# A trunk of S5 layer, attention and two routed expert layers

A Trainium2 kernel in Tile, and a series of changes to it. Each change is traced through the code, then its result is given.

The kernel carries 256 tokens of width 1024 in the SBUF tile `h` through an S5 layer, an expert layer, an attention layer and a second expert layer. Weight blocks of [128, 2048] are loaded by `fetch` on `nc.sync` into tiles of tag `w`; `block` returns a prefetched block or loads one, and `grow` and `shrink` change which pools supply the slots. An expert layer runs `NQ` = 8 rounds of four experts: `place` and `gather` collect up to `CAP` = 32 tokens per expert into an `xg` tile, `first` and `second` apply the weights, and `scatter` sums all rounds in four `acc` banks of PSUM. Tokens beyond `CAP` are handled by the conditional block in `overflow`. Tile derives the semaphores and gives out the slots, so a tile that finds no free slot waits until an earlier tile of its tag has had its last use.

## The kernel

This version passes the check below. Parts that the changes do not touch are left out, as marked.

~~~python
import math
from contextlib import ExitStack
from types import SimpleNamespace
import concourse.bass as bass
import concourse.tile as tile
from concourse import mybir
from concourse._compat import with_exitstack
from concourse.masks import make_identity
F32 = mybir.dt.float32
F32R = mybir.dt.float32r
BF = mybir.dt.bfloat16
I32 = mybir.dt.int32
AF = mybir.ActivationFunctionType
OP = mybir.AluOpType
AX = mybir.AxisListType.X
PSUM = bass.MemoryType.PSUM
D = 1024
T = 256
KD = 8
NE = 32
CAP = 32
NQ = NE // 4
EPS = 1e-6
BIG = 1e30
MAGIC = 12582912.0
LN2_HI = 0.693145751953125
LN2_LO = 1.4286067653e-06
C_C, C_LNG, C_KVG, C_ADAB, C_FB = 0, 8, 40, 48, 136
C_KG, C_QG = 137, 138
C_RB, C_LRE, C_LIM, C_LDT, C_GB, C_S5D, C_N = 140, 212, 244, 276, 308, 340, 356
@with_exitstack
def trunk(ctx: ExitStack, tc: tile.TileContext, A, out, ring=12, ring2=4, ring3=5, ring4=3, ring5=4, lpb=2, TK=2):
    nc = tc.nc
    V, S, G, PE = nc.vector, nc.scalar, nc.gpsimd, nc.tensor
    ENGINES = {e.engine for e in (V, S, G, PE)}
    const = ctx.enter_context(tc.tile_pool(name="const", bufs=1))
    small = ctx.enter_context(tc.tile_pool(name="small", bufs=2))
    wpool = ctx.enter_context(tc.tile_pool(name="ring", bufs=ring))
    slots = [wpool] * ring
    turn_ = [0]
    psum = ctx.enter_context(tc.tile_pool(name="psum", bufs=1, space=PSUM))
    def acc_tile():
        return psum.tile([128, 512], F32, tag="acc", name="acc", bufs=4)
    def mm_tile():
        return psum.tile([128, 512], F32, tag="mm", name="mm", bufs=4)
    ahead, later = [], []
    def new_slot():
        turn_[0] = (turn_[0] + 1) % len(slots)
        return slots[turn_[0]].tile([128, 2048], F32, tag="w", name="w")
    def fetch(src):
        t = new_slot()
        nc.sync.dma_start(t, src)
        return t
    def block(name, *idx):
        for i, (b, t) in enumerate(ahead):
            if b == (name, idx):
                del ahead[i]
                return t
        if (name, idx) in later:
            later.remove((name, idx))
        return fetch(A[name][idx])
    def prefetch(name, *idx):
        ahead.append(((name, idx), fetch(A[name][idx])))
    def set_slots(*pools):
        at = sorted(((j + 0.5) / n, i) for i, (_, n) in enumerate(pools) for j in range(n))
        slots[:] = [pools[i][0] for _, i in at]
    def grow(es, name, n, side="left"):
        pool = es.enter_context(tc.tile_pool(name=name, bufs=n, side=side))
        extra.append((pool, n))
        set_slots((wpool, ring), *extra)
    extra = []
    def shrink():
        extra.clear()
        set_slots((wpool, ring))
    cols = const.tile([128, C_N], F32, name="cols")
    nc.scalar.dma_start(cols, A["cols"])
    h = const.tile([128, 2, D], F32, name="h")
    nc.scalar.dma_start(h, A["x"].rearrange("(i p) d -> p i d", p=128))
    smallw = const.tile([128, KD, 88], F32, name="smallw")
    ident = const.tile([128, 128], F32, name="ident")
    make_identity(nc, ident)
    tri = const.tile([128, 128], F32, name="tri")
    trib = const.tile([128, 128], BF, name="trib")
    onesb = const.tile([128, 128], BF, name="onesb")
    V.memset(onesb, 1.0)
    ones = const.tile([128, 128], F32, name="ones")
    V.memset(ones, 1.0)
    slot = const.tile([128, CAP], F32, name="slot")
    G.iota(slot, pattern=[[1, CAP]], base=1, channel_multiplier=0, allow_small_or_imprecise_dtypes=True)
    desc = const.tile([128, NE], F32, name="desc")
    G.iota(desc, pattern=[[-1, NE]], base=NE, channel_multiplier=0, allow_small_or_imprecise_dtypes=True)
    nhalf = const.tile([128, 16], F32, name="nhalf")
    V.memset(nhalf, -0.5)
    hpi = const.tile([128, 1], F32, name="hpi")
    V.memset(hpi, math.pi / 2)
    sc = const.tile([128, KD], F32, name="sc")
    S.activation(sc, cols[:, C_C:C_C + KD], AF.Silu)
    def sc32(k):
        return sc[:, k:k + 1].to_broadcast([128, 32])
    diag = const.tile([128, 32], F32, name="diag")
    for q in range(4):
        r = slice(32 * q, 32 * q + 32)
        G.tensor_copy(diag[r, :], ident[r, r])
    def bands(w):
        return w.rearrange("p (k q i) -> p q k i", q=4, i=32)
    def as_columns(ps, n, dst, bias):
        t = small.tile([128, 512], F32, tag="rows", name="bandsum", bufs=1)
        v = t[:, 0:32 * n].rearrange("p (k i) -> p k i", i=32)
        V.tensor_tensor(v, ps[:, 0:32 * n].rearrange("p (k i) -> p k i", i=32),
                        diag[:, None, :].to_broadcast([128, n, 32]), op=OP.mult)
        V.tensor_reduce(dst, v, axis=AX, op=OP.add)
        V.tensor_tensor(dst, dst, bias, op=OP.add)
    def ada_cols(name, bias, lng, sh, g):
        ps = mm_tile()
        for k in range(KD):
            w = bands(block(name, k))
            for q in range(4):
                PE.matmul(ps[32 * q:32 * q + 32, :], sc32(k), w[:, q], start=k == 0, stop=k == KD - 1)
            if k < KD - 1:
                yield
        m = small.tile([128, 16], F32, tag="mod", name="mod")
        as_columns(ps, 16, m, cols[:, bias:bias + 16])
        V.tensor_copy(sh, m[:, 0:8])
        V.scalar_tensor_tensor(g, m[:, 8:16], 1.0, cols[:, lng:lng + 8], op0=OP.add, op1=OP.mult)
        yield
    pick = const.tile([128, 2, 128], F32, name="pick")
    V.memset(pick, 0.0)
    for q in range(4):
        V.memset(pick[32 * q:32 * q + 1, q % 2, :], 1.0)
    def ada_cols_pe(name, j, put):
        ps = mm_tile()
        for b, w in enumerate([block(name, j, b) for b in range(4)]):
            for kk in range(2):
                for q in range(4):
                    PE.matmul(ps[32 * q:32 * q + 32, 0:256], sc32(2 * b + kk),
                              bands(w[:, 1024 * kk:1024 * kk + 1024])[:, q],
                              start=b + kk == 0, stop=b == 3 and kk == 1)
        put(ps)
        yield
    def ada_gate_pe(name, j, li, gbc, at_once=False):
        ps = mm_tile() if at_once else acc_tile()
        rows = small.tile([128, 512], F32, tag="rows", name="rows", bufs=1)
        G.memset(rows, 0.0)
        for n in range(2):
            nc.scalar.dma_start(rows[32 * n:32 * n + 1, :], A["gbias"][li, n:n + 1, :])
        for b, w in enumerate([block(name, j, b) for b in range(4)]):
            for q in range(4):
                PE.matmul(ps[32 * q:32 * q + 32, :], sc32(2 * b + q // 2), w[:, 512 * q:512 * q + 512],
                          start=b == 0, stop=b == 3)
            if not at_once:
                yield
        ins = V.tensor_tensor(rows, ps, rows, op=OP.add)
        if not at_once:
            tc.keep_in_program_order(ins)
        yield
        for n in range(2):
            pt = mm_tile()
            PE.matmul(pt, pick[:, n, :], rows, start=True, stop=True)
            S.activation(gbc[:, 512 * n:512 * n + 512], pt, AF.Copy)
    def silu_row(pool):
        o = pool.tile([128, D], F32, name="scr")
        for n in range(2):
            pt = mm_tile()
            for k in range(4):
                PE.matmul(pt[:, 128 * k:128 * k + 128], sc[:, 4 * n + k:4 * n + k + 1].to_broadcast([128, 128]), ident,
                          start=True, stop=True)
            S.activation(o[:, 512 * n:512 * n + 512], pt, AF.Copy)
        return o
    def ada_cols_v(name, j, sc_row, dst, bias, lng=None):
# ... lines 170 to 176 left out
        V.tensor_tensor(dst, dst, cols[:, bias:bias + 8], op=OP.add)
        if lng is not None:
            V.scalar_tensor_tensor(dst, dst, 1.0, cols[:, lng:lng + 8], op0=OP.add, op1=OP.mult)
    def as_shift(bias, sh):
        return lambda ps: as_columns(ps, 8, sh, cols[:, bias:bias + 8])
    def as_gain(bias, lng, g):
        def put(ps):
            as_columns(ps, 8, g, cols[:, bias + 8:bias + 16])
            V.scalar_tensor_tensor(g, g, 1.0, cols[:, lng:lng + 8], op0=OP.add, op1=OP.mult)
        return put
    def run(g, n=99):
        for _ in range(n):
            if next(g, 0) == 0:
                return
    def mod_tiles(name):
        return (const.tile([128, KD], F32, name="sh" + name), const.tile([128, KD], F32, name="g" + name))
    def gate_tile(pool):
        return pool.tile([128, D], F32, tag="gbc", name="gbc", bufs=1)
    def new_ssq():
        return small.tile([128, 2, 2], F32, tag="ssq", name="ssq")
    def square(ssq, i, n):
        S.activation(mm_tile(), h[:, i, 512 * n:512 * n + 512], AF.Square, accum_out=ssq[:, i, n:n + 1])
    def rms(ssq, xs, i):
        ms = small.tile([128, 1], F32, tag="ms", name="ms")
        V.tensor_scalar(ms, ssq[:, i, 0:1], 1.0 / D, EPS, op0=OP.mult, op1=OP.add)
        V.scalar_tensor_tensor(ms, ssq[:, i, 1:2], 1.0 / D, ms, op0=OP.mult, op1=OP.add)
        rstd = small.tile([128, 1], F32, tag="rstd", name="rstd")
        G.tensor_tensor(rstd, ms, nhalf[:, 0:1], op=OP.pow)
        V.tensor_scalar(xs[:, i, :], h[:, i, :], rstd, None, op0=OP.mult)
    def across(xs, kk, pt):
        for k2 in range(2):
            k = 2 * kk + k2
            for i in range(2):
                PE.transpose(pt[:, 256 * k2 + 128 * i:256 * k2 + 128 * i + 128],
                             xs[:, i, 128 * k:128 * k + 128], ident)
        return pt
# ... lines 213 to 223 left out
    def add(src, i, n):
        s = slice(512 * n, 512 * n + 512)
        V.tensor_tensor(h[:, i, s], src, h[:, i, s], op=OP.add)
    def add_gated(src, gbc, i, n, pool, tag="res", bufs=2):
        t = pool.tile([128, 512], F32, tag=tag, name=tag, bufs=bufs)
        V.tensor_tensor(t, src, gbc[:, 512 * n:512 * n + 512], op=OP.mult)
        add(t, i, n)
    def exp_parts(pool, x, shape, both=True):
        def t(n):
            return pool.tile(shape, F32, tag="ex" + n, name="ex" + n, bufs=1)
        n, f, p, e = t("n"), t("f"), t("p"), t("e")
        ei = pool.tile(shape, I32, tag="exi", name="exi", bufs=1)
# ... lines 236 to 249 left out
    def router(l, sh, g):
        sw = smallw[:, :, 16 + 36 * l:52 + 36 * l]
        c36 = small.tile([128, 36], F32, tag="c36", name="c36", bufs=1)
        t = small.tile([128, 512], F32, tag="rows", name="wsh", bufs=1)[:, :36 * KD].rearrange("p (k e) -> p k e", e=36)
        V.tensor_tensor(t, sw, sh[:, :, None].to_broadcast([128, KD, 36]), op=OP.mult)
        V.tensor_reduce(c36, t.rearrange("p k e -> p e k"), axis=AX, op=OP.add)
        pc = mm_tile()
        PE.matmul(pc[:, :36], ones, c36, start=True, stop=True)
        V.tensor_tensor(c36, pc[:, :36], cols[:, C_RB + 36 * l:C_RB + 36 * l + 36], op=OP.add)
        V.tensor_tensor(sw, sw, g[:, :, None].to_broadcast([128, KD, 36]), op=OP.mult)
        return c36
    orders = [[(n, (l, q, j)) for q in range(NQ) for n, m in (("wa", 8), ("wb", 4)) for j in range(m)]
              for l in range(2)]
    def load(l):
        while orders[l] and len(ahead) < len(slots) - 1:
            n, i = orders[l].pop(0)
            prefetch(n, *i)
    def moe(l, sh, g, gbc, c36, slots_):
        es = ExitStack()
        if slots_:
            grow(es, f"ring2{l}", slots_)
        ma = es.enter_context(tc.tile_pool(name=f"moe{l}", bufs=1))
        def rows_tile(n):
            return ma.tile([128, KD, 128], F32, tag="xg", name=n, bufs=2)
        hTs = [rows_tile("hT") for _ in range(2)]
        sw = smallw[:, :, 16 + 36 * l:52 + 36 * l]
        mb = []
        rstd = ma.tile([128, 2], F32, name="rstds")
        def across(i, n):
            pt = mm_tile()
            for k4 in range(4):
                k = 4 * n + k4
                PE.transpose(pt[:, 128 * k4:128 * k4 + 128], h[:, i, 128 * k:128 * k + 128], ident)
            o = hTs[i][:, 4 * n:4 * n + 4, :]
            src = pt.rearrange("p (k t) -> p k t", k=4)
            if i:
                V.tensor_copy(o, src)
            else:
                S.activation(o, src, AF.Copy)
        def norm(ssq):
            ms = small.tile([128, 2], F32, tag="ms2", name="ms2")
            V.tensor_scalar(ms, ssq[:, :, 0], 1.0 / D, EPS, op0=OP.mult, op1=OP.add)
            V.scalar_tensor_tensor(ms, ssq[:, :, 1], 1.0 / D, ms, op0=OP.mult, op1=OP.add)
            G.tensor_tensor(rstd, ms, nhalf[:, 0:2], op=OP.pow)
        def t2(n, w):
            return ma.tile([128, 2, w], F32, name=n)
# ... lines 296 to 299 left out
        selb = ma.tile([128, 2, NE], BF, name="selb")
        pls = []
        def logits(i, n):
            if not pls:
                pls.append(acc_tile())
            for k in range(4 * n, 4 * n + 4):
                PE.matmul(pls[0][:, 64 * i:64 * i + 36], hTs[i][:, k, :], sw[:, k],
                          start=k == 0 and i == 0, stop=k == KD - 1, skip_group_check=True)
# ... lines 308 to 311 left out
            def rank_first(x, w, mx):
                V.tensor_reduce(mx[:, i], x, axis=AX, op=OP.max)
                yield
                V.scalar_tensor_tensor(cand[:, i, 0:w], x, mx[:, i], desc[:, NE - w:], op0=OP.is_equal, op1=OP.mult)
                yield
                V.tensor_reduce(top[:, i], cand[:, i, 0:w], axis=AX, op=OP.max)
                yield
# ... lines 319 to 335 left out
        def weigh():
# ... lines 337 to 344 left out
            PE.matmul(pr[:, 64:96], onesb, selb[:, 0, :], start=True, stop=False)
            PE.matmul(pr[:, 64:96], onesb, selb[:, 1, :], start=False, stop=True)
            V.scalar_tensor_tensor(rk.rearrange("p i e -> p (i e)"), pr[:, 0:64], 1.0,
                                   selb.rearrange("p i e -> p (i e)"), op0=OP.add, op1=OP.mult)
            most = ma.tile([128, 1], F32, name="most")
            mosti = ma.tile([128, 1], I32, name="mosti")
# ... lines 351 to 353 left out
        def gate_values():
# ... lines 355 to 358 left out
            for i in range(2):
                V.tensor_scalar(gates[:, i], o1[:, i], w1[:, i], None, op0=OP.mult)
                V.scalar_tensor_tensor(gates[:, i], o2[:, i], e2[:, i], gates[:, i], op0=OP.mult, op1=OP.add)
        scs, xgs, Ps, acc = {}, {}, {}, []
        shp = [128, 4, CAP]
        def place(q):
            P = mb[0].tile([128, 2, 4, CAP], F32, tag="P", name="P", bufs=1)
            Pr = mb[0].tile([128, 2, 4, CAP], F32, tag="Pr", name="Pr", bufs=1)
            e = slice(4 * q, 4 * q + 4)
            for i in range(2):
                V.tensor_tensor(P[:, i], slot[:, None, :].to_broadcast(shp), rk[:, i, e, None].to_broadcast(shp),
                                op=OP.is_equal)
                V.tensor_scalar(Pr[:, i], P[:, i], rstd[:, i:i + 1], None, op0=OP.mult)
            Ps[q] = P, Pr
        def gather(q):
            Pr = Ps[q][1]
            xg = xgs[q] = rows_tile("xg")
            for n in range(2):
                px = mm_tile()
                for c4 in range(4):
                    c = 4 * n + c4
                    for i in range(2):
                        PE.matmul(px[:, 128 * c4:128 * c4 + 128], h[:, i, 128 * c:128 * c + 128],
                                  Pr[:, i].rearrange("p a b -> p (a b)"), start=i == 0, stop=i == 1)
                for c4 in range(4):
                    c = 4 * n + c4
                    src = px[:, 128 * c4:128 * c4 + 128]
                    if c4 % 2:
                        V.tensor_scalar(xg[:, c], src, g[:, c:c + 1], sh[:, c:c + 1], op0=OP.mult, op1=OP.add)
                    else:
                        S.activation(xg[:, c], src, AF.Identity, bias=sh[:, c:c + 1], scale=g[:, c:c + 1])
        def spread(q):
            P = Ps.pop(q)[0]
            e = slice(4 * q, 4 * q + 4)
            pS = mm_tile()
            for i in range(2):
                V.tensor_tensor(P[:, i], P[:, i], gates[:, i, e, None].to_broadcast(shp), op=OP.mult)
                PE.transpose(pS[:, 128 * i:128 * i + 128], P[:, i].rearrange("p a b -> p (a b)"), ident)
            Sc = scs[q] = mb[0].tile([128, T], F32, tag="Sc", name="Sc", bufs=2)
            V.tensor_copy(Sc, pS[:, :T])
        def turned(a):
            pa = mm_tile()
            for f in range(2):
                PE.transpose(pa[:, 128 * f:128 * f + 128], a[:, 128 * f:128 * f + 128], ident)
            aT = mb[0].tile([128, 256], F32, tag="aT", name="aT", bufs=2)
            V.tensor_copy(aT, pa[:, 0:256])
            return aT
        def first(q, between):
# ... lines 407 to 415 left out
            a = mb[0].tile([128, 256], F32, tag="a", name="a", bufs=2)
            S.activation(a, ph[:, 0:256], AF.Silu)
            V.tensor_tensor(a, a, ph[:, 256:512], op=OP.mult)
            return a
        def second(q, aT, y, n):
            py = mm_tile()
            for f in range(2):
                w = block("wb", l, q, 2 * n + f)
                for s in range(4):
                    PE.matmul(py[32 * s:32 * s + 32, :], aT[:, 128 * f + 32 * s:128 * f + 32 * s + 32],
                              w[:, 512 * s:512 * s + 512], start=f == 0, stop=f == 1)
            c = slice(512 * n, 512 * n + 512)
            V.tensor_tensor(y[:, c], py, gbc[:, c], op=OP.mult)
        def scatter(q, y, n, done=None):
            for i in range(2):
                PE.matmul(acc[i][n], scs[q][:, 128 * i:128 * i + 128], y[:, 512 * n:512 * n + 512],
                          start=q == 0, stop=q == NQ - 1, skip_group_check=True)
                if done:
                    done(i, n, acc[i][n])
        def overflow(rv):
            with tc.If(rv > CAP):
                gov = t2("gov", NE)
                V.tensor_scalar(gov, rk, float(CAP) + 0.5, None, op0=OP.is_gt)
                V.tensor_tensor(gov, gov, gates, op=OP.mult)
                hnT = [mb[0].tile([128, KD, 128], F32, tag="y", name="hnT", bufs=2) for _ in range(2)]
                for i in range(2):
                    x = mb[0].tile([128, 256], F32, tag="aT", name="dr", bufs=2)[:, 0:128]
                    V.tensor_scalar(x, ident, rstd[:, i:i + 1], None, op0=OP.mult)
                    for kk in range(2):
                        pt = mm_tile()
                        for k4 in range(4):
                            k = 4 * kk + k4
                            o = pt[:, 128 * k4:128 * k4 + 128]
                            PE.matmul(o, h[:, i, 128 * k:128 * k + 128], x, start=True, stop=True)
                            V.tensor_scalar(hnT[i][:, k, :], o, g[:, k:k + 1], sh[:, k:k + 1],
                                            op0=OP.mult, op1=OP.add)
                with tc.For_i(0, NQ, 1) as q:
                    gcol = t2("gcol", 4)
                    nc.sync.dma_start(gcol, gov.rearrange("p i (q s) -> p i q s", s=4)[:, :, bass.ds(q, 1), :]
                                      .rearrange("p i o s -> p i (o s)"))
                    for s in range(4):
                        c = slice(512 * s, 512 * s + 512)
                        def part(name, j):
                            w = new_slot()[:, 0:1024].rearrange("p (k n) -> p k n", k=2)
                            nc.sync.dma_start(w, A[name][l, bass.ds(q, 1), 2 * j:2 * j + 2, :, c]
                                              .rearrange("o k p n -> p (o k) n"))
                            return w
                        ph = [mm_tile() for _ in range(2)]
                        for kp in range(4):
                            w = part("wa", kp)
                            for i in range(2):
                                for kk in range(2):
                                    PE.matmul(ph[i], hnT[i][:, 2 * kp + kk, :], w[:, kk],
                                              start=kp + kk == 0, stop=kp == 3 and kk == 1)
                        aTs = []
                        for i in range(2):
                            a = mb[0].tile([128, 256], F32, tag="a", name="oa", bufs=2)
                            S.activation(a, ph[i][:, 0:256], AF.Silu)
                            V.scalar_tensor_tensor(a, a, gcol[:, i, s:s + 1], ph[i][:, 256:512],
                                                   op0=OP.mult, op1=OP.mult)
                            aTs.append(turned(a))
                        for n in range(2):
                            w = part("wb", n)
                            py = [mm_tile() for _ in range(2)]
                            for f in range(2):
                                for i in range(2):
                                    PE.matmul(py[i], aTs[i][:, 128 * f:128 * f + 128], w[:, f],
                                              start=f == 0, stop=f == 1)
                            for i in range(2):
                                for c2 in range(2):
                                    r = slice(256 * c2, 256 * c2 + 256)
                                    t = mb[0].tile([128, 256], F32, tag="aT", name="ot", bufs=2)
                                    V.tensor_tensor(t, py[i][:, r], gbc[:, 512 * n + 256 * c2:512 * n + 256 * c2 + 256],
                                                    op=OP.mult)
                                    PE.matmul(acc[i][n][:, r], ident, t, start=False, stop=False,
                                              skip_group_check=True)
        def start(gated, ssq, fill, after):
            with tc.manual_schedule(engines=ENGINES):
                steps = [gated(i) for i in range(2)]
                for st in steps:
                    next(st)
                for i, st in enumerate(steps):
                    next(st)
                    across(i, 1)
                    square(ssq, i, 1)
                    logits(i, 1)
                after()
                mb.append(es.enter_context(tc.tile_pool(name=f"moeb{l}", bufs=1, side="right")))
                norm(ssq)
                step(fill, 4)
                for _ in zip(*[route_tile(pls[0], i) for i in range(2)]):
                    pass
                mosti = weigh()
                place(0)
                gather(0)
                gate_values()
            load(l)
            return mosti
        def experts(mosti, fill, done, tail=()):
            y = None
            for q in range(NQ):
                last = q == NQ - 1
                work = {}
                if q == NQ // 2:
                    scatter(q - 1, y, 1)
                    overflow(nc.values_load(mosti[0:1, 0:1], min_val=0, max_val=T))
                elif q:
                    work[1] = lambda y=y: scatter(q - 1, y, 1)
                a = first(q, work)
                if q == 0:
                    step(fill, 99)
                    acc[:] = [[acc_tile() for _ in range(2)] for _ in range(2)]
                spread(q)
                if not last:
                    place(q + 1)
                    gather(q + 1)
                aT = turned(a)
                y = mb[0].tile([128, D], F32, tag="y", name="y", bufs=2)
                second(q, aT, y, 0)
                if last:
                    scatter(q, y, 0, done)
                second(q, aT, y, 1)
                if last:
                    scatter(q, y, 1, done)
                else:
                    scatter(q, y, 0)
            if l == 0:
                shrink()
            step(list(tail), 99)
            es.close()
        return SimpleNamespace(across=across, logits=logits, start=start, experts=experts)
    sh00, g00 = mod_tiles("00")
# ... lines 548 to 553 left out
    def step(work, n=1):
        for _ in range(n):
            while work and next(work[0], 0) == 0:
                work.pop(0)
    t32 = [128, 32]
    uy = ExitStack()
    yp = uy.enter_context(tc.tile_pool(name="uy", bufs=1, side="right"))
    gb00 = gate_tile(yp)
    uT = yp.tile([128, 8, T], F32, name="uT")
    s5 = ExitStack()
    sp = s5.enter_context(tc.tile_pool(name="s5", bufs=1))
    hnT = sp.tile([128, KD, T], F32, name="hnT")
    braw = sp.tile([128, 2, 32, 32], F32, name="braw")
    craw = sp.tile([128, 2, 32, 32], F32, name="craw")
    hp = ExitStack()
    hpool = hp.enter_context(tc.tile_pool(name="hn0", bufs=1))
    for k in range(KD):
        prefetch("ada00s", k)
    for k in range(ring - KD if ring > KD else 0):
        prefetch("win", k)
    jmp = hpool.tile([128, 128], F32, name="jmp")
    G.iota(jmp, pattern=[[1, 128]], base=0, channel_multiplier=-1, allow_small_or_imprecise_dtypes=True)
    def st(n):
        return sp.tile(t32, F32, name=n)
# ... lines 578 to 580 left out
    def turn(x):
        V.tensor_scalar(rnd, x, MAGIC, -MAGIC, op0=OP.add, op1=OP.add)
        V.tensor_tensor(x, x, rnd, op=OP.subtract)
    TWO_PI = 2 * math.pi * (1 - 1e-7)
# ... lines 585 to 593 left out
    cosT = sp.tile([128, 32, 64], F32, name="cosT")
    sinT = sp.tile([128, 32, 64], F32, name="sinT")
    tix = sp.tile([128, 64], F32, name="tix")
# ... lines 597 to 622 left out
    xs = hpool.tile([128, 2, D], F32, name="xs")
# ... lines 624 to 627 left out
    kre = sp.tile([128, 2, 32], F32, name="kre")
    kim = sp.tile([128, 2, 32], F32, name="kim")
# ... lines 630 to 658 left out
    half = sp.tile([128, 2], F32, name="half")
# ... lines 660 to 662 left out
    keep = sp.tile([128, 2, 64], F32, name="keep")
# ... lines 664 to 674 left out
    modulate(xs, sh00, g00, lambda kk: hnT[:, 2 * kk:2 * kk + 2, :], turned_xs)
    def drive_u(m, ps):
        if m not in wu and m // 2 not in wu:
            wu[m // 2] = block("win", m // 2)
# ... lines 679 to 689 left out
    lp = s5.enter_context(tc.tile_pool(name="s5loop", bufs=1))
# ... lines 691 to 697 left out
    kds = [sp.tile([128, 2, 2, 64], F32, name=f"kd{j}") for j in range(2)]
# ... lines 699 to 704 left out
    def prepare_b(m):
        p4 = slice(4 * m, 4 * m + 4)
        ab = lp.tile([128, 2, 2, 2, 2, 32], F32, tag="ab", name="ab", bufs=1)
        t1 = lp.tile([128, 2, 4, 32], F32, tag="abt", name="abt", bufs=1)
        t2 = lp.tile([128, 2, 4, 32], F32, tag="abu", name="abu", bufs=1)
# ... lines 710 to 713 left out
        def halves(x):
            return x.rearrange("p (h q) c -> p h (q c)", h=2)
        def at(ri, v):
            return ab[:, ri, :, v].rearrange("p h q c -> p h (q c)")
        V.tensor_tensor(at(0, 0), halves(t1[:, 0]), halves(t2[:, 1]), op=OP.subtract)
# ... lines 719 to 722 left out
    def flip_b(m):
# ... lines 724 to 729 left out
        bz = bzs[m] = lp.tile([128, 2, 2, 2, 128], F32, tag="bz", name="bz", bufs=1)
        for pr in range(2):
            S.activation(bz[:, pr].rearrange("p v r s -> p (v r s)"), pt, AF.Copy, scale=half[:, pr:pr + 1])
    def prepare_c(m):
        p4 = slice(4 * m, 4 * m + 4)
        cz = lp.tile([128, 3, 2, 4, 32], F32, tag="cz", name="cz", bufs=2)
        t1 = lp.tile([128, 2, 2, 4, 32], F32, tag="ct1", name="ct1", bufs=1)
        t2 = lp.tile([128, 2, 2, 4, 32], F32, tag="ct2", name="ct2", bufs=1)
# ... lines 738 to 752 left out
    def direct(m, pk):
        cz, _ = czs[m]
        for q in range(4):
            o = slice(32 * (q % 2), 32 * (q % 2) + 32)
            for ri in range(2):
                PE.matmul(pk[o, 32 * (q // 2):32 * (q // 2) + 32], braw[:, ri, 4 * m + q, :], cz[:, ri, 0, q, :],
                          start=ri == 0, stop=ri == 1)
    def direct_d(m, pk):
        kd = czs[m][1]
        for q in range(2):
            r = slice(32 * q, 32 * q + 32)
            V.tensor_tensor(kd[r, :, 0, r], pk[r, 0:64].rearrange("p (h c) -> p h c", h=2), kd[r, :, 0, r], op=OP.add)
    def drive(m):
        m1 = lp.tile([128, 2, 2, 4, 64], F32, tag="m1", name="m1", bufs=lpb)
        m2 = lp.tile([128, 2, 2, 4, 64], F32, tag="m2", name="m2", bufs=lpb)
# ... lines 768 to 782 left out
    def scan(m, hf):
        m1, m2 = ms_[m][:2]
        if not hf:
            rt = lp.tile([128, 2, 4, 64], F32, tag="rt", name="rt", bufs=1)
# ... lines 787 to 792 left out
        if not hf:
            p4 = slice(4 * m, 4 * m + 4)
            carry = lp.tile([128, 2, 4], F32, tag="carry", name="carry", bufs=2)
            c2 = lp.tile([128, 2, 4], F32, tag="c2", name="c2", bufs=2)
# ... lines 797 to 803 left out
    def turn_back(m):
        m1, m2, _ = ms_[m]
        p4 = slice(4 * m, 4 * m + 4)
        for dst, tab in ((m1, cosT), (m2, sinT)):
            V.tensor_tensor(dst.rearrange("p h r a j -> p (h r) a j"), m2.rearrange("p h r a j -> p (h r) a j"),
                            tab[:, None, p4, :].to_broadcast([128, 4, 4, 64]), op=OP.mult)
# ... lines 810 to 828 left out
    def value(m):
        if m % 2 == 0:
            wval[m // 2] = block("woutv", m // 2)
        for t in range(2):
            for n in range(2):
                c0 = 1024 * (m % 2) + 512 * n
                PE.matmul(val[t][n], uT[:, m, 128 * t:128 * t + 128], wval[m // 2][:, c0:c0 + 512],
                          start=m == 0, stop=m == 7)
# ... lines 837 to 865 left out
    M = moe(0, sh01, g01, gb01, router(0, sh01, g01), ring2)
    step(side, 99)
    gp = uy.enter_context(tc.tile_pool(name="gate", bufs=1, side="right"))
    vg = gp.tile([128, 2, D], F32, name="vg")
    uH, uL = (gp.tile([128, KD, T], F32R, name=n) for n in ("uH", "uL"))
# ... lines 871 to 874 left out
    def split_u(m):
        S.activation(uH[:, m], uT[:, m], AF.Copy)
        V.tensor_tensor(uL[:, m], uT[:, m], uH[:, m].bitcast(F32), op=OP.subtract)
    def split_w(w):
        o = gp.tile([128, 2, 512], F32R, tag="ws", name="ws", bufs=3)
        S.activation(o[:, 0], w, AF.Copy)
        V.tensor_tensor(o[:, 1], w, o[:, 0].bitcast(F32), op=OP.subtract)
        return o
    def gated(pg, i, n):
        sg = gp.tile([128, 512], F32, tag="sg", name="sg", bufs=2)
        S.activation(sg, pg, AF.Sigmoid)
        yield
        V.tensor_tensor(sg, sg, vg[:, i, 512 * n:512 * n + 512], op=OP.mult)
        add(sg, i, n)
        yield
    split_u(0)
    for n in range(2):
        pg = [mm_tile() for _ in range(2)]
        for m in range(8):
# ... lines 894 to 898 left out
            for i in range(2):
                for u, b in ((uH, 0), (uL, 0), (uH, 1)):
                    PE.matmul(pg[i], u[:, m, 128 * i:128 * i + 128], o[:, b], start=m == 0 and b == 0 and u is uH,
                              stop=m == 7 and b == 1)
            if n and m == 0:
# ... lines 904 to 914 left out
        pg0 = pg
    more = ExitStack()
    def after():
        uy.close()
        grow(more, "ring3", ring3, "right")
    mosti = M.start(lambda i: gated(pg[i], i, 1), ssq, fill, after)
    ssq2 = new_ssq()
    def add_square(i, n, src):
        add(src, i, n)
        square(ssq2, i, n)
    gb11 = gate_tile(small)
    A2 = [1, 1, 1, 1]
    M.experts(mosti, fill, add_square)
    more.close()
    es = ExitStack()
    ap = es.enter_context(tc.tile_pool(name="heads", bufs=1))
    e2 = ExitStack()
    tp = e2.enter_context(tc.tile_pool(name="fox", bufs=1, side="right"))
    ev = ExitStack()
    vp = ev.enter_context(tc.tile_pool(name="values", bufs=1, side="right"))
    gb10 = gate_tile(tp)
# ... lines 936 to 940 left out
    VP = [9, 9, 4, 3]
# ... lines 942 to 946 left out
    def quarters(b):
        return (0, 2, 1, 3) if b == ("wo", 3) else range(4)
    def split_next():
# ... lines 950 to 959 left out
        o = tp.tile([128, 2, 512], F32R, tag="ws", name="ws", bufs=3)
# ... lines 961 to 963 left out
    def quarter():
        while len(ready) < 3 and (todo or rest_blocks or rest):
            split_next()
        turns[0] += 1
        if turns[0] % VP[turns[0] // 20 % 4] == 0:
            step(vwork)
        return ready.pop(0)
    between = []
    def tick(n=1):
        for _ in range(n):
            while between and next(between[0], 0) == 0:
                between.pop(0)
    def hn_parts(xs, sh, g, also=None):
        o = tp.tile([128, KD, 2, T], F32R, tag="hn", name="hn", bufs=1)
# ... lines 978 to 982 left out
        for kk in range(4):
            xf = tp.tile([128, 2, T], F32, tag="xf", name="xf", bufs=2)
# ... lines 985 to 997 left out
    xs = tp.tile([128, 2, D], F32, tag="xs", name="xs", bufs=1)
# ... lines 999 to 1003 left out
    kn = ap.tile([128, 2, 16, 66], F32, name="kn")
    qn = ap.tile([128, 2, 16, 66], F32, name="qn")
    v = vp.tile([128, 2, D], F32, name="v")
    G.memset(kn[:, :, :, 65:66], 1.0)
    G.memset(qn[:, :, :, 64:65], 1.0)
    pz = acc_tile()
    def forget_logits(kk, x):
        for k2 in range(2):
            k = 2 * kk + k2
            PE.matmul(pz[:16, :T], smallw[:, k, 0:16], x[:, k2, :], start=k == 0, stop=k == KD - 1)
# ... lines 1014 to 1024 left out
    gqk = tp.tile([128, 1], F32, name="gqk")
    V.tensor_tensor(gqk, cols[:, C_KG:C_KG + 1], cols[:, C_QG:C_QG + 1], op=OP.mult)
    V.tensor_scalar(gqk[0:64], gqk[0:64], 1.0 / 8, None, op0=OP.mult)
    def head_norm(dst):
        def use(n, pk):
            ss = [ap.tile([128, 8], F32, tag="ss", name="ss", bufs=2) for _ in range(2)]
            rs = [ap.tile([128, 8], F32, tag="rs", name="rs", bufs=2) for _ in range(2)]
            sqs = []
            for i in range(2):
                sq = tp.tile([128, 512], F32, tag="xf", name="sq", bufs=2)
# ... lines 1035 to 1048 left out
    def use_v(n, pk):
        for i in range(2):
            S.activation(v[:, i, 512 * n:512 * n + 512], pk[i], AF.Copy)
        yield
    def forget_gates():
        zT = ap.tile([16, T], F32, name="zT")
# ... lines 1055 to 1059 left out
        def a32(n):
            return ap.tile(t32, F32, name="f_" + n)
# ... lines 1062 to 1087 left out
    mask = vp.tile([128, 2, 128], F32, name="mask")
# ... lines 1089 to 1092 left out
    def turned_heads(hg):
        ts = hts[hg] = []
        for src, nm in ((kn, "kA"), (qn, "qA")):
            dst = ap.tile([66, 4, T], F32, tag=nm, name=nm, bufs=1)
# ... lines 1097 to 1110 left out
    def weights(hg):
        kA, qA = hts.pop(hg)
        prs = hps[hg] = []
        for qt in range(2):
            w = 128 * (qt + 1)
            pr = vp.tile([128, 4, w], F32, tag=f"pr{qt}", name="pr", bufs=1)
            prs.append(pr)
            mx = small.tile([128, 4], F32, tag="mx", name="mx")
            sm = small.tile([128, 4], F32, tag="sm", name="sm")
# ... lines 1120 to 1137 left out
    def turned_weights(hg):
# ... lines 1139 to 1142 left out
        pT = vp.tile([128, 4, 3, 128], F32, tag="pT", name="pT", bufs=2)
# ... lines 1144 to 1158 left out
    def ahead_of_moe():
        while todo:
            b = todo.pop(0)
            rest_blocks.append(b)
            prefetch(*b)
        while later:
            n, i = later.pop(0)
            prefetch(n, *i)
        while gate_blocks:
            prefetch(*gate_blocks.pop(0))
        load(1)
    def release():
        es.close()
        grow(er, "ring4", ring4)
        ahead_of_moe()
        return
        yield
    def both(*gs):
        gs = list(gs)
        while gs:
            for g in list(gs):
                if next(g, 0) == 0:
                    gs.remove(g)
                else:
                    yield
# ... lines 1184 to 1214 left out
    def split_values(hg):
        o = sgT[:, 2 * hg:2 * hg + 2, :]
        hi, lo = oT[:, 2 * hg:2 * hg + 2, 0, :], oT[:, 2 * hg:2 * hg + 2, 1, :]
        S.activation(hi, o, AF.Copy)
        V.tensor_tensor(lo, o, hi.bitcast(F32), op=OP.subtract)
    def out_proj(hg):
        for c in quarters(("wo", hg)):
            w = quarter()
            m, n = 2 * hg + c // 2, c % 2
            for i in range(2):
                for a, b in ((0, 0), (1, 0), (0, 1)):
                    PE.matmul(wacc[i][n], oT[:, m, a, 128 * i:128 * i + 128], w[:, b],
                              start=m + a + b == 0, stop=m == 7 and b == 1)
            if hg < 3:
                tick(1 + c % 2)
# ... lines 1230 to 1239 left out
    sgT = tp.tile([128, 8, T], F32, tag="xs", name="sgT", bufs=1)
# ... lines 1241 to 1256 left out
    oT = tp.tile([128, KD, 2, T], F32R, tag="hn", name="oT", bufs=1)
# ... lines 1258 to 1266 left out
    split_values(3)
    tick(99)
    ev.close()
    grow(er, "ring5", ring5)
    ahead_of_moe()
    out_proj(2)
    step(vwork, 99)
# ... lines 1274 to 1277 left out
    M = moe(1, sh11, g11, gb11, c36, 0)
# ... lines 1279 to 1283 left out
    def added(i):
        yield
        add(wacc[i][1], i, 1)
        yield
    mosti = M.start(added, ssq, fill, lambda: None)
    def add_out(i, n, src):
        add(src, i, n)
        c = slice(512 * n, 512 * n + 512)
        nc.sync.dma_start(out[0, 128 * i:128 * i + 128, c], h[:, i, c])
    M.experts(mosti, fill, add_out)
    er.close()
def layouts(x, c, ln_g, ada_w, ada_b, s5_w_in, s5_lambda_re, s5_lambda_im, s5_log_dt, s5_b_re, s5_b_im,
# ... lines 1296 to 1299 left out
    def col(a):
        return np.asarray(a).reshape(-1, 128).T
# ... lines 1302 to 1311 left out
    cols[:, C_S5D:C_S5D + 16] = np.tile(np.asarray(s5_d[0]).reshape(16, 64).T, (2, 1))
# ... lines 1313 to 1316 left out
    def pairs(a):
        return np.asarray(a).reshape(32, 2, 64).transpose(1, 2, 0).reshape(128, 32)
# ... lines 1319 to 1333 left out
    def by_state(re, im):
        o = np.zeros((2, 64, 2, 32, 2, 16), f)
        for ri, a in enumerate((re, im)):
            a = np.asarray(a).reshape(32, 2, 64, 16)
            for s in range(2):
                o[s, :, ri, :, s] = a[:, s].transpose(1, 0, 2)
        return o.reshape(128, 2, 32, 32)
    s5b = by_state(s5_b_re[0], s5_b_im[0])
    s5c = by_state(np.asarray(s5_c_re[0]).transpose(0, 2, 1), np.asarray(s5_c_im[0]).transpose(0, 2, 1))
    def rows(w, per):
        k, n = w.shape
        return w.reshape(k // 128 // per, per, 128, n).transpose(0, 2, 1, 3).reshape(-1, 128, per * n)
    def chunks(w):
        n = w.shape[1] // 512
        return w.reshape(2, 4, 128, n, 512).transpose(3, 0, 2, 1, 4).reshape(n, 2, 128, 2048)
    def bands(w):
        n = w.shape[1] // 256
        return w.reshape(8, 128, n, 256).transpose(2, 1, 0, 3).reshape(n, 128, 2048)
    d = {"x": np.asarray(x)[0], "cols": cols, "smallw": smallw, "s5b": s5b, "s5c": s5c}
    def over(w):
        return w.T.reshape(4, 2, 128, D).transpose(0, 2, 1, 3).reshape(4, 128, 2 * D)
    def sets(w, turned=()):
        return np.stack([over(w[:, D * j:D * j + D]) if j in turned else rows(w[:, D * j:D * j + D], 2)
                         for j in range(w.shape[1] // D)])
    d["gbias"] = ab[:, 2 * D:].reshape(4, 2, 512)
    d["ada00s"], d["ada00g"] = rows(aw[0][:, :2 * D], 1), sets(aw[0][:, 2 * D:])
    d["ada01"], d["ada10"], d["ada11"] = sets(aw[1]), sets(aw[2]), sets(aw[3], (0, 1))
    d["kvada"] = sets(np.asarray(kv_ada_w))
    d["win"] = bands(np.asarray(s5_w_in[0]))
    w = np.asarray(s5_w_out[0])
    d["woutv"], d["woutg"] = rows(w[:, :D], 2), chunks(w[:, D:])
    d["wk"], d["wv"] = chunks(kvw[:, :D]), chunks(kvw[:, D:2 * D])
    w = np.asarray(fox_w_qg[0])
    d["wq"], d["wog"] = chunks(w[:, :D]), bands(w[:, D:])
    d["wo"] = rows(np.asarray(fox_w_o[0]), 2)
    w13 = np.concatenate([np.asarray(moe_w1), np.asarray(moe_w3)], axis=-1)
    d["wa"] = w13.reshape(2, NQ, 4, KD, 128, 512).transpose(0, 1, 3, 4, 2, 5).reshape(2, NQ, KD, 128, 2048)
    d["wb"] = (np.asarray(moe_w2).reshape(2, NQ, 4, 2, 128, 2, 512).transpose(0, 1, 5, 3, 4, 2, 6)
               .reshape(2, NQ, 4, 128, 2048))
    return {n: np.ascontiguousarray(a) for n, a in d.items()}
def kernel(**inputs):
    import concourse.bacc as bacc
    from concourse.bass_utils import run_bass_kernel_spmd
    arrays = layouts(**inputs)
    nc = bacc.Bacc("TRN2", target_bir_lowering=False, num_devices=1, dynamic_dma_scratch_size=1024)
    A = {n: nc.dram_tensor(n, a.shape, mybir.dt.from_np(a.dtype), kind="ExternalInput").ap()
         for n, a in arrays.items()}
    out = nc.dram_tensor("out_0_dram", (1, T, D), F32, kind="ExternalOutput").ap()
    with tile.TileContext(nc, schedule_with_timeline_sim=True) as tc:
        trunk(tc, A, out)
    r = run_bass_kernel_spmd(nc, [arrays], core_ids=[0])
    return r.results[0]["out_0_dram"]
~~~

## The check

Each version is built for the chip and then run in the instruction-level simulator with its race detector on. The run must end, and the outputs must be finite and agree with the reference within bounds. A version can fail by a data race (a PSUM bank conflict among them), a semaphore race, a deadlock, NaN or inf, wrong values, a read of memory that it has not written, or a refusal by the build. The simulator fills memory that was never written with NaN and refuses most reads of bytes that still belong to an earlier tile. Tile gives a tile its slot at its first write; tiles of one tag take their slots in the order in which the code first writes them, while other ready work may be reordered; a deadlock over slots is found when the kernel is built.

## Change 1, to the kernel above

This one passes the check and is taken as given; some later changes start from it.

~~~diff
--- before.py
+++ after.py
@@ -45,8 +45,9 @@
         return psum.tile([128, 512], F32, tag="mm", name="mm", bufs=4)
     ahead, later = [], []
     def new_slot():
+        pool = slots[turn_[0]]
         turn_[0] = (turn_[0] + 1) % len(slots)
-        return slots[turn_[0]].tile([128, 2048], F32, tag="w", name="w")
+        return pool.tile([128, 2048], F32, tag="w", name="w")
     def fetch(src):
         t = new_slot()
         nc.sync.dma_start(t, src)
@@ -61,17 +62,15 @@
         return fetch(A[name][idx])
     def prefetch(name, *idx):
         ahead.append(((name, idx), fetch(A[name][idx])))
-    def set_slots(*pools):
-        at = sorted(((j + 0.5) / n, i) for i, (_, n) in enumerate(pools) for j in range(n))
-        slots[:] = [pools[i][0] for _, i in at]
-    def grow(es, name, n, side="left"):
+    def grow(es, name, n, side="left", first=False):
         pool = es.enter_context(tc.tile_pool(name=name, bufs=n, side=side))
-        extra.append((pool, n))
-        set_slots((wpool, ring), *extra)
-    extra = []
+        rest = slots[turn_[0]:] + slots[:turn_[0]]
+        slots[:] = [pool] * n + rest if first else rest + [pool] * n
+        turn_[0] = 0
     def shrink():
-        extra.clear()
-        set_slots((wpool, ring))
+        rest = slots[turn_[0]:] + slots[:turn_[0]]
+        slots[:] = [p for p in rest if p is wpool]
+        turn_[0] = 0
     cols = const.tile([128, C_N], F32, name="cols")
     nc.scalar.dma_start(cols, A["cols"])
     h = const.tile([128, 2, D], F32, name="h")
@@ -123,10 +122,10 @@
         V.tensor_copy(sh, m[:, 0:8])
         V.scalar_tensor_tensor(g, m[:, 8:16], 1.0, cols[:, lng:lng + 8], op0=OP.add, op1=OP.mult)
         yield
-    pick = const.tile([128, 2, 128], F32, name="pick")
+    pick = const.tile([128, 2], F32, name="pick")
     V.memset(pick, 0.0)
     for q in range(4):
-        V.memset(pick[32 * q:32 * q + 1, q % 2, :], 1.0)
+        V.memset(pick[32 * q:32 * q + 1, q % 2:q % 2 + 1], 1.0)
     def ada_cols_pe(name, j, put):
         ps = mm_tile()
         for b, w in enumerate([block(name, j, b) for b in range(4)]):
@@ -155,7 +154,7 @@
         yield
         for n in range(2):
             pt = mm_tile()
-            PE.matmul(pt, pick[:, n, :], rows, start=True, stop=True)
+            PE.matmul(pt, pick[:, n:n + 1].to_broadcast([128, 128]), rows, start=True, stop=True)
             S.activation(gbc[:, 512 * n:512 * n + 512], pt, AF.Copy)
     def silu_row(pool):
         o = pool.tile([128, D], F32, name="scr")
@@ -451,13 +450,13 @@
                                             op0=OP.mult, op1=OP.add)
                 with tc.For_i(0, NQ, 1) as q:
                     gcol = t2("gcol", 4)
-                    nc.sync.dma_start(gcol, gov.rearrange("p i (q s) -> p i q s", s=4)[:, :, bass.ds(q, 1), :]
+                    G.dma_start(gcol, gov.rearrange("p i (q s) -> p i q s", s=4)[:, :, bass.ds(q, 1), :]
                                       .rearrange("p i o s -> p i (o s)"))
                     for s in range(4):
                         c = slice(512 * s, 512 * s + 512)
                         def part(name, j):
-                            w = new_slot()[:, 0:1024].rearrange("p (k n) -> p k n", k=2)
-                            nc.sync.dma_start(w, A[name][l, bass.ds(q, 1), 2 * j:2 * j + 2, :, c]
+                            w = mb[0].tile([128, 2, 512], F32, tag="ow", name="ow", bufs=1)
+                            G.dma_start(w, A[name][l, bass.ds(q, 1), 2 * j:2 * j + 2, :, c]
                                               .rearrange("o k p n -> p (o k) n"))
                             return w
                         ph = [mm_tile() for _ in range(2)]
@@ -516,7 +515,7 @@
             for q in range(NQ):
                 last = q == NQ - 1
                 work = {}
-                if q == NQ // 2:
+                if q == NQ - 2:
                     scatter(q - 1, y, 1)
                     overflow(nc.values_load(mosti[0:1, 0:1], min_val=0, max_val=T))
                 elif q:
@@ -569,7 +568,7 @@
     hpool = hp.enter_context(tc.tile_pool(name="hn0", bufs=1))
     for k in range(KD):
         prefetch("ada00s", k)
-    for k in range(ring - KD if ring > KD else 0):
+    for k in range(2):
         prefetch("win", k)
     jmp = hpool.tile([128, 128], F32, name="jmp")
     G.iota(jmp, pattern=[[1, 128]], base=0, channel_multiplier=-1, allow_small_or_imprecise_dtypes=True)
@@ -916,7 +915,7 @@
     more = ExitStack()
     def after():
         uy.close()
-        grow(more, "ring3", ring3, "right")
+        grow(more, "ring3", ring3, "right", True)
     mosti = M.start(lambda i: gated(pg[i], i, 1), ssq, fill, after)
     ssq2 = new_ssq()
     def add_square(i, n, src):
@@ -1267,7 +1266,7 @@
     split_values(3)
     tick(99)
     ev.close()
-    grow(er, "ring5", ring5)
+    grow(er, "ring5", ring5, first=True)
     ahead_of_moe()
     out_proj(2)
     step(vwork, 99)
@@ -1375,7 +1374,7 @@
     import concourse.bacc as bacc
     from concourse.bass_utils import run_bass_kernel_spmd
     arrays = layouts(**inputs)
-    nc = bacc.Bacc("TRN2", target_bir_lowering=False, num_devices=1, dynamic_dma_scratch_size=1024)
+    nc = bacc.Bacc("TRN2", target_bir_lowering=False, num_devices=1, dynamic_dma_scratch_size=2048)
     A = {n: nc.dram_tensor(n, a.shape, mybir.dt.from_np(a.dtype), kind="ExternalInput").ap()
          for n, a in arrays.items()}
     out = nc.dram_tensor("out_0_dram", (1, T, D), F32, kind="ExternalOutput").ap()
~~~

## Change 2, to the kernel above

~~~diff
--- before.py
+++ after.py
@@ -270,7 +270,7 @@
             grow(es, f"ring2{l}", slots_)
         ma = es.enter_context(tc.tile_pool(name=f"moe{l}", bufs=1))
         def rows_tile(n):
-            return ma.tile([128, KD, 128], F32, tag="xg", name=n, bufs=2)
+            return ma.tile([128, KD, 128], F32, tag="xg", name=n, bufs=3)
         hTs = [rows_tile("hT") for _ in range(2)]
         sw = smallw[:, :, 16 + 36 * l:52 + 36 * l]
         mb = []
~~~

The change raises the `xg` tag in `rows_tile` from two buffers to three. Two things are to be checked: whether the pool `moe{l}` with a third [128, KD, 128] tile fits in SBUF beside all pools open at the same time, and whether each `hT` and `xg` tile has its last read before the tile three allocations later takes its slot.

The third `[128, KD, 128]` tile costs 8 × 128 × 4 = 4,096 bytes per partition. `after` closes `uy` before `ring3` and `moeb0` open, so the large tenants of the first expert layer are `ring` 98,304, `ring20` 32,768, `ring3` 40,960, `moeb0` 16,384, three `xg` slots 12,288 and `h` 8,192, together 208,896 bytes. The other printed tiles, led by `gbc`, `smallw`, `rows` and `cols`, add about 16 KiB. The Trainium skill's page "SBUF — State Buffer" gives 224 KiB per partition, 229,376 bytes, of which `dynamic_dma_scratch_size=1024` asks little. The sum fits. Before `after`, the printed tiles of `uy` and its gate pool take 53,248 bytes, less than the 57,344 of `ring3` and `moeb0`.

The tag's tiles come in the order `hT`, `hT`, `xgs[0]`, `xgs[1]` and so on. Both `hT` are read by `logits` in `start`, before `gather(0)`; `xgs[1]` and `xgs[2]` succeed them. From then on `gather(q + 1)` in round `q` succeeds `xgs[q - 2]`, the input of `first(q - 2, work)` two rounds earlier. Each slot is thus awaited only on reads that stand earlier in the code and do not need the new tile.

Verdict: it passes the check.

Result: the version passed the check.

## Change 3, on top of change 1

~~~diff
--- before.py
+++ after.py
@@ -524,10 +524,10 @@
                 if q == 0:
                     step(fill, 99)
                     acc[:] = [[acc_tile() for _ in range(2)] for _ in range(2)]
-                spread(q)
                 if not last:
                     place(q + 1)
                     gather(q + 1)
+                spread(q)
                 aT = turned(a)
                 y = mb[0].tile([128, D], F32, tag="y", name="y", bufs=2)
                 second(q, aT, y, 0)
@@ -568,7 +568,7 @@
     hpool = hp.enter_context(tc.tile_pool(name="hn0", bufs=1))
     for k in range(KD):
         prefetch("ada00s", k)
-    for k in range(2):
+    for k in range(ring - KD if ring > KD else 0):
         prefetch("win", k)
     jmp = hpool.tile([128, 128], F32, name="jmp")
     G.iota(jmp, pattern=[[1, 128]], base=0, channel_multiplier=-1, allow_small_or_imprecise_dtypes=True)
~~~

The change moves `spread(q)` after `place(q + 1)` and `gather(q + 1)`, and prefetches `ring - KD` blocks of `win` instead of two. Two things are to be checked: whether the `win` prefetches fit the `w` slots without waiting on blocks read later, and whether the `P` slot that `place(q + 1)` writes is free while `spread(q)` has yet to read its own `P`.

The opening prefetches are 8 blocks of `ada00s` and `ring - KD` = 4 of `win`, 12 first writes into the 12 slots of `ring`. None of them waits, and `ada_cols` takes `ada00s` in the order of `k`. That place holds.

`P` has `bufs=1`, and `place(0)` in `start` fills it. Its last readers are in `spread(0)`: the multiply by `gates` and `PE.transpose(pS[:, 128 * i:128 * i + 128], ...)`. `pS` is an `mm` tile, and so are the two `px` tiles of `gather(1)`, which the code now writes before `pS`. Tiles of one tag are first written in code order, so the transposes cannot be moved ahead of `px`.

The circle closes in round 0. `place(1)` needs the one `P` slot, which the old `P` holds until the transposes into `pS`. `pS` must follow `px`. `px` is the product with the new `Pr`, and `V.tensor_scalar(Pr[:, i], P[:, i], ...)` computes that from the new `P`, which has no slot. Round 0 cannot finish, and the weight blocks of later rounds remain unread.

Verdict: it deadlocks.

Result: the version deadlocked.

~~~text
DeadlockException: Deadlock detected!
Tile w_2633 (needed by I-2634, InstDMACopy from kernel.py::53) is waiting for a slot of tag 'w' (without tag= or offset=, a tile's tag is its name) of pool 'ring3' (bufs=5); all of that tag's slots are held by w_2283, w_2285, w_2287, w_2289, w_2291.
Tile P_2350 (needed by I-2352, InstTensorTensor from kernel.py::368) is waiting for a slot of tag 'P' (without tag= or offset=, a tile's tag is its name) of pool 'moeb0' (bufs=1); all of that tag's slots are held by P_2241.
Tile w_2565 (needed by I-2566, InstDMACopy from kernel.py::53) is waiting for a slot of tag 'w' (without tag= or offset=, a tile's tag is its name) of pool 'ring' (bufs=12); all of that tag's slots are held by w_2090, w_2092, w_2094, w_2293, w_2295, w_2297, w_2299, w_2503, w_2509, w_2517, w_2523, w_2533.
[cut]
~~~

## Change 4, on top of change 2

This one passes the check and is taken as given; some later changes start from it.

~~~diff
--- before.py
+++ after.py
@@ -29,7 +29,7 @@
 C_KG, C_QG = 137, 138
 C_RB, C_LRE, C_LIM, C_LDT, C_GB, C_S5D, C_N = 140, 212, 244, 276, 308, 340, 356
 @with_exitstack
-def trunk(ctx: ExitStack, tc: tile.TileContext, A, out, ring=12, ring2=4, ring3=5, ring4=3, ring5=4, lpb=2, TK=2):
+def trunk(ctx: ExitStack, tc: tile.TileContext, A, out, ring=10, ring2=4, ring3=5, ring4=3, ring5=4, lpb=2, TK=2):
     nc = tc.nc
     V, S, G, PE = nc.vector, nc.scalar, nc.gpsimd, nc.tensor
     ENGINES = {e.engine for e in (V, S, G, PE)}
@@ -95,8 +95,8 @@
     V.memset(hpi, math.pi / 2)
     sc = const.tile([128, KD], F32, name="sc")
     S.activation(sc, cols[:, C_C:C_C + KD], AF.Silu)
-    def sc32(k):
-        return sc[:, k:k + 1].to_broadcast([128, 32])
+    sc32 = const.tile([128, KD, 32], F32, name="sc32")
+    V.tensor_copy(sc32, sc[:, :, None].to_broadcast([128, KD, 32]))
     diag = const.tile([128, 32], F32, name="diag")
     for q in range(4):
         r = slice(32 * q, 32 * q + 32)
@@ -115,7 +115,7 @@
         for k in range(KD):
             w = bands(block(name, k))
             for q in range(4):
-                PE.matmul(ps[32 * q:32 * q + 32, :], sc32(k), w[:, q], start=k == 0, stop=k == KD - 1)
+                PE.matmul(ps[32 * q:32 * q + 32, :], sc32[:, k, :], w[:, q], start=k == 0, stop=k == KD - 1)
             if k < KD - 1:
                 yield
         m = small.tile([128, 16], F32, tag="mod", name="mod")
@@ -132,7 +132,7 @@
         for b, w in enumerate([block(name, j, b) for b in range(4)]):
             for kk in range(2):
                 for q in range(4):
-                    PE.matmul(ps[32 * q:32 * q + 32, 0:256], sc32(2 * b + kk),
+                    PE.matmul(ps[32 * q:32 * q + 32, 0:256], sc32[:, 2 * b + kk, :],
                               bands(w[:, 1024 * kk:1024 * kk + 1024])[:, q],
                               start=b + kk == 0, stop=b == 3 and kk == 1)
         put(ps)
@@ -145,7 +145,7 @@
             nc.scalar.dma_start(rows[32 * n:32 * n + 1, :], A["gbias"][li, n:n + 1, :])
         for b, w in enumerate([block(name, j, b) for b in range(4)]):
             for q in range(4):
-                PE.matmul(ps[32 * q:32 * q + 32, :], sc32(2 * b + q // 2), w[:, 512 * q:512 * q + 512],
+                PE.matmul(ps[32 * q:32 * q + 32, :], sc32[:, 2 * b + q // 2, :], w[:, 512 * q:512 * q + 512],
                           start=b == 0, stop=b == 3)
             if not at_once:
                 yield
@@ -362,7 +362,7 @@
         scs, xgs, Ps, acc = {}, {}, {}, []
         shp = [128, 4, CAP]
         def place(q):
-            P = mb[0].tile([128, 2, 4, CAP], F32, tag="P", name="P", bufs=1)
+            P = mb[0].tile([128, 2, 4, CAP], F32, tag="P", name="P", bufs=2)
             Pr = mb[0].tile([128, 2, 4, CAP], F32, tag="Pr", name="Pr", bufs=1)
             e = slice(4 * q, 4 * q + 4)
             for i in range(2):
@@ -437,16 +437,16 @@
                 gov = t2("gov", NE)
                 V.tensor_scalar(gov, rk, float(CAP) + 0.5, None, op0=OP.is_gt)
                 V.tensor_tensor(gov, gov, gates, op=OP.mult)
-                hnT = [mb[0].tile([128, KD, 128], F32, tag="y", name="hnT", bufs=2) for _ in range(2)]
+                hnT = [rows_tile("hnT") for _ in range(2)]
                 for i in range(2):
-                    x = mb[0].tile([128, 256], F32, tag="aT", name="dr", bufs=2)[:, 0:128]
-                    V.tensor_scalar(x, ident, rstd[:, i:i + 1], None, op0=OP.mult)
+                    x = mb[0].tile([128, D], F32, tag="y", name="xn", bufs=2)
+                    V.tensor_scalar(x, h[:, i], rstd[:, i:i + 1], None, op0=OP.mult)
                     for kk in range(2):
                         pt = mm_tile()
                         for k4 in range(4):
                             k = 4 * kk + k4
                             o = pt[:, 128 * k4:128 * k4 + 128]
-                            PE.matmul(o, h[:, i, 128 * k:128 * k + 128], x, start=True, stop=True)
+                            PE.transpose(o, x[:, 128 * k:128 * k + 128], ident)
                             V.tensor_scalar(hnT[i][:, k, :], o, g[:, k:k + 1], sh[:, k:k + 1],
                                             op0=OP.mult, op1=OP.add)
                 with tc.For_i(0, NQ, 1) as q:
@@ -456,7 +456,7 @@
                     for s in range(4):
                         c = slice(512 * s, 512 * s + 512)
                         def part(name, j):
-                            w = new_slot()[:, 0:1024].rearrange("p (k n) -> p k n", k=2)
+                            w = mb[0].tile([128, 2, 512], F32, tag="y", name="ow", bufs=2)
                             nc.sync.dma_start(w, A[name][l, bass.ds(q, 1), 2 * j:2 * j + 2, :, c]
                                               .rearrange("o k p n -> p (o k) n"))
                             return w
@@ -516,7 +516,7 @@
             for q in range(NQ):
                 last = q == NQ - 1
                 work = {}
-                if q == NQ // 2:
+                if last:
                     scatter(q - 1, y, 1)
                     overflow(nc.values_load(mosti[0:1, 0:1], min_val=0, max_val=T))
                 elif q:
@@ -525,10 +525,10 @@
                 if q == 0:
                     step(fill, 99)
                     acc[:] = [[acc_tile() for _ in range(2)] for _ in range(2)]
-                spread(q)
                 if not last:
                     place(q + 1)
                     gather(q + 1)
+                spread(q)
                 aT = turned(a)
                 y = mb[0].tile([128, D], F32, tag="y", name="y", bufs=2)
                 second(q, aT, y, 0)
@@ -1375,7 +1375,7 @@
     import concourse.bacc as bacc
     from concourse.bass_utils import run_bass_kernel_spmd
     arrays = layouts(**inputs)
-    nc = bacc.Bacc("TRN2", target_bir_lowering=False, num_devices=1, dynamic_dma_scratch_size=1024)
+    nc = bacc.Bacc("TRN2", target_bir_lowering=False, num_devices=1)
     A = {n: nc.dram_tensor(n, a.shape, mybir.dt.from_np(a.dtype), kind="ExternalInput").ap()
          for n, a in arrays.items()}
     out = nc.dram_tensor("out_0_dram", (1, T, D), F32, kind="ExternalOutput").ap()
~~~

## Change 5, on top of change 1

~~~diff
--- before.py
+++ after.py
@@ -436,27 +436,27 @@
                 gov = t2("gov", NE)
                 V.tensor_scalar(gov, rk, float(CAP) + 0.5, None, op0=OP.is_gt)
                 V.tensor_tensor(gov, gov, gates, op=OP.mult)
-                hnT = [mb[0].tile([128, KD, 128], F32, tag="y", name="hnT", bufs=2) for _ in range(2)]
+                hnT = [rows_tile("hnT") for _ in range(2)]
                 for i in range(2):
-                    x = mb[0].tile([128, 256], F32, tag="aT", name="dr", bufs=2)[:, 0:128]
-                    V.tensor_scalar(x, ident, rstd[:, i:i + 1], None, op0=OP.mult)
+                    x = mb[0].tile([128, D], F32, tag="y", name="xn", bufs=2)
+                    V.tensor_scalar(x, h[:, i], rstd[:, i:i + 1], None, op0=OP.mult)
                     for kk in range(2):
                         pt = mm_tile()
                         for k4 in range(4):
                             k = 4 * kk + k4
                             o = pt[:, 128 * k4:128 * k4 + 128]
-                            PE.matmul(o, h[:, i, 128 * k:128 * k + 128], x, start=True, stop=True)
+                            PE.transpose(o, x[:, 128 * k:128 * k + 128], ident)
                             V.tensor_scalar(hnT[i][:, k, :], o, g[:, k:k + 1], sh[:, k:k + 1],
                                             op0=OP.mult, op1=OP.add)
                 with tc.For_i(0, NQ, 1) as q:
                     gcol = t2("gcol", 4)
-                    G.dma_start(gcol, gov.rearrange("p i (q s) -> p i q s", s=4)[:, :, bass.ds(q, 1), :]
+                    nc.sync.dma_start(gcol, gov.rearrange("p i (q s) -> p i q s", s=4)[:, :, bass.ds(q, 1), :]
                                       .rearrange("p i o s -> p i (o s)"))
                     for s in range(4):
                         c = slice(512 * s, 512 * s + 512)
                         def part(name, j):
-                            w = mb[0].tile([128, 2, 512], F32, tag="ow", name="ow", bufs=1)
-                            G.dma_start(w, A[name][l, bass.ds(q, 1), 2 * j:2 * j + 2, :, c]
+                            w = mb[0].tile([128, 2, 512], F32, tag="y", name="ow", bufs=2)
+                            nc.sync.dma_start(w, A[name][l, bass.ds(q, 1), 2 * j:2 * j + 2, :, c]
                                               .rearrange("o k p n -> p (o k) n"))
                             return w
                         ph = [mm_tile() for _ in range(2)]
~~~

The change makes `overflow` build `hnT` in `rows_tile` slots from a scaled `x`, load its weights into `y` slots, and issue its loads from `nc.sync`. Two things are to be checked: whether both `hnT` tiles can get `xg` slots while `xgs[q]` awaits its read in `first(q)`, and whether `xn` and `ow` take `y` slots whose earlier contents are no longer needed.

`rows_tile` has `bufs=2`, and `overflow` is called in round 6 before `first(q, work)`. `gather(6)` filled `xgs[6]` in round 5, and `first(6, work)` has yet to read it, so one `xg` slot is taken. The two `hnT` tiles live together through the loop, and an `If` block is scheduled as a discrete unit: it needs two slots and one is free.

The held slot is released only by the products of `first(6, work)`. They go to `ph` in PSUM, where the tags are `acc`, whose four buffers are the open sums, and `mm`. The block's own `pt`, `ph` and `py` are `mm` tiles written earlier in the code, and first writes of one tag keep code order. So `first(6, work)` waits for the block, the block waits for a second `xg` slot, and that slot waits for `first(6, work)`.

The `y` place holds: `scatter(q - 1, y, 1)` was the last read of round 5's `y`, and `xn` and `ow` are each read before the second tile after them. The block never starts, and the later `spread(6)` and `place(7)` stop behind it.

Verdict: it deadlocks.

Result: the version deadlocked.

~~~text
DeadlockException: Deadlock detected!
Tile w_3680 (needed by I-3681, InstDMACopy from kernel.py::53) is waiting for a slot of tag 'w' (without tag= or offset=, a tile's tag is its name) of pool 'ring3' (bufs=5); all of that tag's slots are held by w_3469, w_3475, w_3481, w_3487, w_3493.
Tile P_3515 (needed by I-3517, InstTensorTensor from kernel.py::368) is waiting for a slot of tag 'P' (without tag= or offset=, a tile's tag is its name) of pool 'moeb0' (bufs=1); all of that tag's slots are held by P_2983.
Tile w_3658 (needed by I-3659, InstDMACopy from kernel.py::53) is waiting for a slot of tag 'w' (without tag= or offset=, a tile's tag is its name) of pool 'ring' (bufs=12); all of that tag's slots are held by w_3457, w_3463, w_3499, w_3555, w_3561, w_3569, w_3575, w_3585, w_3591, w_3599, w_3605, w_3652.
[cut]
~~~

## Change 6, on top of change 4

~~~diff
--- before.py
+++ after.py
@@ -482,13 +482,7 @@
                                     PE.matmul(py[i], aTs[i][:, 128 * f:128 * f + 128], w[:, f],
                                               start=f == 0, stop=f == 1)
                             for i in range(2):
-                                for c2 in range(2):
-                                    r = slice(256 * c2, 256 * c2 + 256)
-                                    t = mb[0].tile([128, 256], F32, tag="aT", name="ot", bufs=2)
-                                    V.tensor_tensor(t, py[i][:, r], gbc[:, 512 * n + 256 * c2:512 * n + 256 * c2 + 256],
-                                                    op=OP.mult)
-                                    PE.matmul(acc[i][n][:, r], ident, t, start=False, stop=False,
-                                              skip_group_check=True)
+                                add_gated(py[i], gbc, i, n, mb[0], "y", 2)
         def start(gated, ssq, fill, after):
             with tc.manual_schedule(engines=ENGINES):
                 steps = [gated(i) for i in range(2)]
~~~

The change has `overflow` add its gated result straight into `h` through `add_gated`, with a `y` tile, instead of accumulating it into `acc` by matmul. Two things are to be checked: whether every read that needs the old `h`, in `gather` and for `hnT`, precedes those adds, and whether the new `y` tile and `ow` can alternate over two slots within the loop.

`overflow` stands in round 7. In `experts`, `gather` is called only under `if not last`, so its last call, `gather(7)`, stands in round 6. Inside the block both `xn` tiles are computed from `h[:, i]` and transposed into `hnT` before `tc.For_i` begins; the loop reads `hnT`, and `h` only in the adds. The only later uses of `h` in this layer are the adds themselves and `done`, which must see the new sum. `add_gated` multiplies by `gbc` and `add` adds into `h`; addition makes that equal to passing through `acc`.

In each `s` the `y` tiles are four `ow` for `wa`, one for `wb`, two result tiles from `add_gated`, one `ow`, and two more results. With two slots each tile succeeds the one two before it. The first result succeeds the fourth `wa` block, read into `ph`, from which `aTs` and `py` come. The second succeeds the `wb` block, read for `py`. The next `ow` and result succeed tiles already read by `add`, and the last result succeeds its `wb` block after `py`. `hnT` lies in `xg` slots, so nothing long-lived holds `y`.

Verdict: it passes the check.

Result: the version passed the check.

## Change 7, on top of change 4

~~~diff
--- before.py
+++ after.py
@@ -516,7 +516,7 @@
             for q in range(NQ):
                 last = q == NQ - 1
                 work = {}
-                if last:
+                if q == NQ - 2:
                     scatter(q - 1, y, 1)
                     overflow(nc.values_load(mosti[0:1, 0:1], min_val=0, max_val=T))
                 elif q:
~~~

The change moves `overflow` and the `scatter` before it from the last round to round `NQ - 2`. Two things are to be checked: whether the two `hnT` tiles and the unread `xgs[q]` fit the three `xg` slots there and leave one for the following `gather`, and whether the matmuls into `acc` from `overflow` fall inside groups already started and not yet stopped.

`rows_tile` has three slots. In round 6 `xgs[6]` is filled and awaits `first(6, work)`; `xgs[4]` and `xgs[5]` were the inputs of rounds 4 and 5. Two slots are free, so 1 + 2 = 3 serves the block. Its last use of `hnT` lies inside it, so when it ends both slots return, and `gather(7)`, later in round 6, takes one. `xn` and `ow` find both `y` slots free, because `scatter(q - 1, y, 1)` just before was the last read of round 5's `y`.

`scatter` sets `start=q == 0` and `stop=q == NQ - 1`. Before the block, rounds 0 to 5 have been added to both halves of each `acc` pair; rounds 6 and 7 follow. The block's `PE.matmul(acc[i][n][:, r], ident, t, start=False, stop=False, ...)` thus meets banks begun over all 512 columns. The Trainium skill's PSUM page states that a matmul without the first flag adds where the written bit is set, and round 0 set it. Round 7 now takes the `elif q` branch, with round 6's `y` bound by `y=y`. `h` is not written here, so `gather(7)` reads the old rows.

Verdict: it passes the check.

Result: the version passed the check.

## Change 8, on top of change 1

~~~diff
--- before.py
+++ after.py
@@ -481,13 +481,7 @@
                                     PE.matmul(py[i], aTs[i][:, 128 * f:128 * f + 128], w[:, f],
                                               start=f == 0, stop=f == 1)
                             for i in range(2):
-                                for c2 in range(2):
-                                    r = slice(256 * c2, 256 * c2 + 256)
-                                    t = mb[0].tile([128, 256], F32, tag="aT", name="ot", bufs=2)
-                                    V.tensor_tensor(t, py[i][:, r], gbc[:, 512 * n + 256 * c2:512 * n + 256 * c2 + 256],
-                                                    op=OP.mult)
-                                    PE.matmul(acc[i][n][:, r], ident, t, start=False, stop=False,
-                                              skip_group_check=True)
+                                add_gated(py[i], gbc, i, n, mb[0], "y", 2)
         def start(gated, ssq, fill, after):
             with tc.manual_schedule(engines=ENGINES):
                 steps = [gated(i) for i in range(2)]
@@ -515,7 +509,7 @@
             for q in range(NQ):
                 last = q == NQ - 1
                 work = {}
-                if q == NQ - 2:
+                if last:
                     scatter(q - 1, y, 1)
                     overflow(nc.values_load(mosti[0:1, 0:1], min_val=0, max_val=T))
                 elif q:
~~~

The change runs `overflow` in the last round and has it add its gated result into `h` through `add_gated` with a `y` tile, instead of accumulating into `acc`. Two things are to be checked: whether every `gather` that needs the old `h` precedes those adds, and whether the new tile can get one of two `y` slots while `hnT` is read throughout the loop.

`overflow` now stands in round 7, and in `experts` `gather` runs only under `if not last`, so `gather(7)` stands in round 6. Within the block, `PE.matmul(o, h[:, i, 128 * k:128 * k + 128], x, ...)` feeds `hnT` before the loop, and the loop reads `h` only in the adds. The adds disturb nothing, and the first place holds.

Both `hnT` tiles are of tag `y` with `bufs=2`, so they hold 2 of 2 slots. `PE.matmul(ph[i], hnT[i][:, 2 * kp + kk, :], ...)` reads them for every `s` from 0 to 3 and in each of the eight trips. The tile in `add_gated` is a third `y`, first wanted at `s` = 0, `n` = 0.

Moving ready work forward gives no release. The two `py` of `n` = 0 hold two `mm` slots until `add_gated` reads them into that tile; the two `py` of `n` = 1 take the others. At `s` = 1 `ph` finds 0 of 4 `mm` slots. So the `y` tile waits for `hnT`, `hnT` for the products at later `s`, those for `mm` slots, and the slots for the `y` tile. The loop cannot pass its first `s`.

Verdict: it deadlocks.

Result: the version deadlocked.

~~~text
DeadlockException: Deadlock detected!
Tile y_3308 (needed by I-3309, InstTensorTensor from kernel.py::228) is waiting for a slot of tag 'y' (without tag= or offset=, a tile's tag is its name) of pool 'moeb0' (bufs=2); all of that tag's slots are held by hnT_3202, hnT_3203.
Tile ow_3336 (needed by I-3337, InstDMACopy from kernel.py::459) is waiting for a slot of tag 'ow' (without tag= or offset=, a tile's tag is its name) of pool 'moeb0' (bufs=1); all of that tag's slots are held by ow_3330.
Tile mm_3328 (needed by I-3332, InstMatmult from kernel.py::467) is waiting for a slot of tag 'mm' (without tag= or offset=, a tile's tag is its name) of pool 'psum' (bufs=4); all of that tag's slots are held by mm_3302, mm_3303, mm_3316, mm_3317.
[cut]
~~~
